# A change to a kernel

A Trainium2 kernel in Tile. Each change is traced through the code before it is run; then its result is given, and at the end why.

## The inputs

From the reference program:

~~~python
D_MODEL = 2048
BATCH = 1
SEQ = 256
DEPTH = 1
N_MEM = 256
NORM_EPS = 1e-6
SSD_WIDTH = D_MODEL // 2
SSD_HEAD_DIM = 64
SSD_HEADS = SSD_WIDTH // SSD_HEAD_DIM
SSD_GROUPS = 2
SSD_HEADS_PER_GROUP = SSD_HEADS // SSD_GROUPS
SSD_STATE = 128
SSD_CONV = 4
SSD_CHUNK = 128
SSD_CONV_DIM = SSD_WIDTH + 2 * SSD_GROUPS * SSD_STATE
SSD_IN = SSD_WIDTH + SSD_CONV_DIM + SSD_HEADS
RWKV_WIDTH = D_MODEL - SSD_WIDTH
RWKV_HEAD_DIM = 64
RWKV_HEADS = RWKV_WIDTH // RWKV_HEAD_DIM
RWKV_DECAY_RANK = 96
RWKV_AAA_RANK = 96
RWKV_GATE_RANK = 256
RWKV_IN = 3 * RWKV_WIDTH + RWKV_DECAY_RANK + RWKV_AAA_RANK + RWKV_GATE_RANK
RWKV_LN_EPS = 64e-5
MIX_WIDTH = SSD_WIDTH + RWKV_WIDTH
D_IN = SSD_IN + RWKV_IN
XATTN_HEADS = 4
XATTN_HEAD_DIM = D_MODEL // XATTN_HEADS
D_FF = 4 * D_MODEL
kernel_name = "hymba_ssd_rwkv7_memxattn_block"
~~~

The reference program's inputs, by name, type and shape:

~~~text
x: float32 [1, 256, 2048]
mem: float32 [1, 256, 2048]
norm_mix_g: float32 [1, 2048]
w_in: float32 [1, 2048, 6096]
ssd_conv_w: float32 [1, 4, 1, 1536]
ssd_conv_b: float32 [1, 1536]
ssd_dt_bias: float32 [1, 16]
ssd_a_log: float32 [1, 16]
ssd_d: float32 [1, 16]
ssd_norm_g: float32 [1, 1024]
rwkv_mu: float32 [1, 3520]
rwkv_w0: float32 [1, 1024]
rwkv_w2: float32 [1, 96, 1024]
rwkv_a0: float32 [1, 1024]
rwkv_a2: float32 [1, 96, 1024]
rwkv_g2: float32 [1, 256, 1024]
rwkv_k_k: float32 [1, 1024]
rwkv_k_a: float32 [1, 1024]
rwkv_r_k: float32 [1, 16, 64]
rwkv_ln_w: float32 [1, 1024]
rwkv_ln_b: float32 [1, 1024]
w_out: float32 [1, 2048, 2048]
norm_x_g: float32 [1, 2048]
norm_mem_g: float32 [1, 2048]
xattn_wq: float32 [1, 2048, 2048]
xattn_wk: float32 [1, 2048, 2048]
xattn_wv: float32 [1, 2048, 2048]
xattn_wo: float32 [1, 2048, 2048]
norm_ffn_g: float32 [1, 2048]
ffn_w1: float32 [1, 2048, 8192]
ffn_w2: float32 [1, 8192, 2048]
final_norm_g: float32 [2048]
~~~

## The kernel

This version passes the check below. Parts that the changes do not touch are left out, as marked.

~~~python
import math
from contextlib import ExitStack
import numpy as np
import concourse.bass as bass
import concourse.tile as tile
from concourse import mybir
from concourse._compat import with_exitstack
from concourse.masks import make_identity
F32 = mybir.dt.float32
F32R = mybir.dt.float32r
AF = mybir.ActivationFunctionType
ALU = mybir.AluOpType
PSUM = bass.MemoryType.PSUM
DRAM = bass.MemoryType.DRAM
P = 128
T = 256
D = 2048
KT = 16
EPS = 1e-6
LN_EPS = 64e-5
DECAY = math.exp(-0.5)
C = 32
NCH = T // C
COLS = {}
NCOL = 0
# ... lines 26 to 34 left out
UNITS = (
# ... lines 36 to 58 left out
def trunk(ctx, tc, xT, memT, cpack, w_in, w2, a2, g2, w_out, wq, wk, wv, wo, w1, w2f, outT):
    nc = tc.nc
    mm = nc.tensor.matmul
    act = nc.scalar.activation
    V = nc.vector
    pool = lambda name, **kw: ctx.enter_context(tc.tile_pool(name=name, **kw))
    cp = pool("cp", bufs=1)
    big = pool("big", bufs=1)
    wp = pool("wp", bufs=1)
    tp = pool("tp", bufs=2)
# ... lines 69 to 71 left out
    def small():
        return sm.tile([P, 512], F32, name="sm")
    def temp():
        return tp.tile([P, T], F32, name="t", bufs=NT)
    ident = cp.tile([P, P], F32, name="ident")
    make_identity(nc, ident)
    ones = cp.tile([P, P], F32, name="ones")
    nc.gpsimd.memset(ones, 1.0)
    bones = cp.tile([P, P], F32, name="bones")
# ... lines 81 to 83 left out
    tri = cp.tile([P, P], F32, name="tri")
    nc.gpsimd.affine_select(out=tri, in_=ones, pattern=[[1, P]], compare_op=ALU.is_ge, fill=0.0, base=0, channel_multiplier=-1)
    mask = cp.tile([P, 2, C], F32, name="mask")
# ... lines 87 to 90 left out
    sel = cp.tile([P, 4 * P], F32R, name="sel")
# ... lines 92 to 94 left out
    sel16 = cp.tile([P, 16], F32R, name="sel16")
# ... lines 96 to 98 left out
    parts = cp.tile([P, T], F32R, name="parts")
    nc.gpsimd.memset(parts.bitcast(F32), 0.0)
    nrt, csp = parts, parts
    rst = cp.tile([P, T], F32, name="rst")
    V.memset(rst, 1.0)
    V.memset(rst.rearrange("p (c t) -> p c t", t=C)[:, :, 0:1], 0.0)
    epsc = cp.tile([P, 2], F32, name="epsc")
    V.memset(epsc[:, 0:1], EPS)
    V.memset(epsc[:, 1:2], LN_EPS)
    warm = cp.tile([P, 1], F32, name="warm")
    act(warm, epsc[:, 0:1], AF.Sqrt)
    pk = cp.tile([P, NCOL], F32, name="pk")
    nc.sync.dma_start(pk, cpack)
    def col(name, i=0):
        return pk[:, COLS[name][0] + i:COLS[name][0] + i + 1]
    def span(t, name, n=None):
        o, k = COLS[name]
        return t[:, o:o + (n or k)]
    pk2 = cp.tile([P, NCOL], F32, name="pk2")
    cv0, cv1 = COLS["conv0"][0], COLS["conv_b"][0] + 12
# ... lines 119 to 124 left out
    ka1 = cp.tile([P, 8], F32, name="ka1")
    V.tensor_scalar(ka1, span(pk2, "k_a"), -1.0, 1.0, ALU.mult, ALU.add)
    def col2(name, i=0):
        return pk2[:, COLS[name][0] + i:COLS[name][0] + i + 1]
    def split(hi, lo, src, scale=None, hi_engine=None):
        if scale is None:
            nc.scalar.copy(hi, src)
            V.tensor_tensor(lo, src, hi.bitcast(F32), ALU.subtract)
        else:
            act(hi, src, AF.Copy, scale=scale)
            V.scalar_tensor_tensor(lo, src, scale, hi.bitcast(F32), ALU.mult, ALU.subtract)
    spare = [None, 0]
    def fetch(w_half, shape):
        n = shape[0] * shape[1]
        raw = wp.tile([P, 1024], F32, name="raw", bufs=RAW)
        nc.sync.dma_start(raw[:, :n], w_half)
        return raw
    def load_half(w_half, shape, raw=None):
        if raw is None:
            with tc.high_priority():
                raw = fetch(w_half, shape)
        spare[1] += 1
        if spare[0] and spare[1] % 4 > 1:
            hi, lo = (x[:, spare[1] % 2] for x in spare[0])
        else:
            hi = wp.tile([P, 1024], F32R, name="hi", bufs=HI)
            lo = wp.tile([P, 1024], F32R, name="lo", bufs=HI)
        n = shape[0] * shape[1]
        with tc.high_priority():
            split(hi[:, :n], lo[:, :n], raw[:, :n])
        return tuple(x[:, :n].rearrange("p (k f) -> p k f", k=shape[0]) for x in (hi, lo))
    def unit(w_u, m, xh, xl, raws=(None, None), interleaved=False):
        halves = [load_half(w_u[:, h * 8 * m:(h + 1) * 8 * m], (8, m), raws[h]) for h in range(2)]
        ps = acc.tile([P, 512], F32, name="acc")
        for h, (wh, wl) in enumerate(halves):
            for j in range(8):
                mm(ps[:m, :T], wh[:, j], xh[:, 8 * h + j], start=h + j == 0, stop=False)
                mm(ps[:m, :T], wh[:, j], xl[:, 8 * h + j], start=False, stop=False)
                if interleaved:
                    mm(ps[:m, :T], wl[:, j], xh[:, 8 * h + j], start=False, stop=h * j == 7)
                if j == 5:
                    beside(PER / 4)
            for j in range(0 if interleaved else 8):
                mm(ps[:m, :T], wl[:, j], xh[:, 8 * h + j], start=False, stop=h * j == 7)
            beside(PER / 4)
        return ps
    def pair_tiles(tag):
        return (big.tile([P, KT, T], F32R, name=f"{tag}hi", tag=f"{tag}hi"),
                big.tile([P, KT, T], F32R, name=f"{tag}lo", tag=f"{tag}lo"))
    def square_into(sq, src, first):
        if first:
            act(sq, src, AF.Square)
        else:
            t = temp()
            act(t, src, AF.Square)
            nc.gpsimd.tensor_tensor(sq, sq, t, ALU.add)
    def rstd_tokens(sq, width, name):
        ps = small()
        for i in range(2):
            for k, q in enumerate(sq):
                mm(ps[:, i:i + 1], q[:, i * P:(i + 1) * P], ones[:, 0:1], start=k == 0, stop=k == len(sq) - 1)
        r = cp.tile([P, 2], F32, name=f"rt_{name}")
        act(r, ps[:, 0:2], AF.Sqrt, bias=epsc[:, 0:1], scale=1.0 / width)
        V.reciprocal(r, r)
        return r
    def over_partitions(r, name, copy=True):
        dg = temp()
        ps = small()
        for i in range(2):
            V.tensor_scalar(dg[:, i * P:(i + 1) * P], ident, r[:, i:i + 1], None, ALU.mult)
            mm(ps[:, i * P:(i + 1) * P], ones, dg[:, i * P:(i + 1) * P], start=True, stop=True)
        if not copy:
            return ps[:, :T]
        b = cp.tile([P, T], F32, name="rb", bufs=3)
        nc.scalar.copy(b, ps[:, :T])
        return b
    ah, al = pair_tiles("A")
    xr = big.tile([P, KT, T], F32, name="xr", tag="Bhi")
    uoff, off = [], 0
    for _, _, m in UNITS:
        uoff.append(off)
        off += P * KT * m
    done = set()
    streams = []
    def beside(part):
        for st_ in streams:
            st_[1] = min(st_[1] + part * st_[2], CAP)
            st_[4] = max(st_[4] - 1, 0)
            while st_[1] > 0 and st_[4] == 0:
                if st_[3] is not None and st_[3] not in done:
                    break
                st_[3] = None
                try:
                    x = next(st_[0])
                except StopIteration:
                    streams.remove(st_)
                    break
                if isinstance(x, tuple):
                    st_[3] = x
                elif isinstance(x, int):
                    st_[4] = x
                else:
                    st_[1] -= x
    def finish(st_):
        while st_ in streams:
            beside(PER / 4)
    def stream(gen, share):
        st_ = [gen, 0.0, share, None, 0]
        streams.append(st_)
        return st_
    def in_half(n, h):
        m = UNITS[n][2]
        return w_in[uoff[n]:uoff[n] + P * KT * m].rearrange("(p c) -> p c", p=P)[:, h * 8 * m:(h + 1) * 8 * m], (8, m)
    def in_unit(n):
        m = UNITS[n][2]
        w_u = w_in[uoff[n]:uoff[n] + P * KT * m].rearrange("(p c) -> p c", p=P)
        return unit(w_u, m, ah, al, (raws[:2], (raws[2], None), (None, None))[min(n, 2)], n == 0)
    raws = []
    x4 = xr.rearrange("p (q k) t -> p q (k t)", q=4)
    for q in range(4):
        nc.sync.dma_start(x4[:, q], xT[:, 4 * q * T:(4 * q + 4) * T])
        if q != 2:
            raws.append(fetch(*in_half(q // 3, q % 3)))
    sx = big.tile([P, 4, 4 * T], F32, name="sx", tag="X16")
    for q in range(4):
        for kt in range(4 * q, 4 * q + 4):
            split(ah[:, kt], al[:, kt], xr[:, kt], col("g_mix", kt))
    for q in range(4):
        act(sx[:, q], x4[:, q], AF.Square)
        if q % 2:
            V.tensor_tensor(sx[:, q], sx[:, q - 1], sx[:, q], ALU.add)
    first = in_unit(0)
    rb = over_partitions(rstd_tokens([sx[:, q, k * T:(k + 1) * T] for q in (1, 3) for k in range(4)], D, "mix"), "mix")
    def shifted(out, ps, name, i, m):
        u = tp.tile([P, T], F32, name="u")
        mu = col(name, i)[:m]
        with tc.high_priority():
            V.tensor_tensor(u[:m], ps[:m, :T], rb[:m], ALU.mult)
            if len(out.shape) == 2:
                act(out, u[:m], AF.Copy, scale=col2(name, i)[:m])
                V.scalar_tensor_tensor(out[:, 1:], u[:m, :T - 1], mu, out[:, 1:], ALU.mult, ALU.add)
            else:
                w = tp.tile([P, T], F32, name="u")
                act(w, u, AF.Copy, scale=col2(name, i))
                V.scalar_tensor_tensor(w[:, 1:], u[:, :T - 1], mu, w[:, 1:], ALU.mult, ALU.add)
                nc.scalar.copy(out, w.rearrange("p (c t) -> p c t", c=NCH))
    lo4 = big.tile([P, 2, T], F32, name="lo4", tag="s4c")
    pw, pa = lo4[:, 0], lo4[:, 1]
    pg = cp.tile([P, 2, T], F32, name="pg")
    dtp = cp.tile([P, T], F32, name="dtp")
    H16 = slice(96, 112)
    ar = big.tile([P, 8, NCH, 2, C], F32, name="ar", tag="Bhi")
    bk = big.tile([P, 8, NCH, 2, C], F32, name="bk", tag="Blo")
    rx = big.tile([P, 16 * T + 8 * NCH], F32, name="rx", tag="X16")
    vtok = rx[:, :8 * T].rearrange("p (i c) -> p i c", i=2)
    pp = rx[:, 8 * T:].rearrange("p (q c t) -> p q c t", q=8, c=NCH)
    yt = rx[:, 8 * T:16 * T].rearrange("p (i c) -> p i c", i=2)
    vb = big.tile([P, 8, T], F32, name="vb", tag="vb")
    tw = big.tile([P, 3, C, C], F32, name="tw", tag="x12")
    w2a2 = big.tile([P, 2, 1024], F32, name="w2a2", tag="Z8")
    nc.gpsimd.dma_start(w2a2[:96, 0], w2)
    nc.gpsimd.dma_start(w2a2[:96, 1], a2)
    HH = (slice(0, 64), slice(64, 128))
    xc = zs = None
    def fill(n):
        nonlocal xc, zs
        kind, i, m = UNITS[n]
        ps = first if n == 0 else in_unit(n)
        if kind == "lw":
            u = tp.tile([P, T], F32, name="u")
            V.tensor_tensor(u[:112], ps[:112, :T], rb[:112], ALU.mult)
            V.tensor_scalar(dtp[H16], u[H16], col("dt_bias")[H16], None, ALU.add)
            act(pw[:96], u[:96], AF.Copy, scale=col2("mu_pw")[:96])
            V.scalar_tensor_tensor(pw[:96, 1:], u[:96, :T - 1], col("mu_pw")[:96], pw[:96, 1:], ALU.mult, ALU.add)
            act(pw[:96], pw[:96], AF.Tanh)
        elif kind == "la":
            shifted(pa[:96], ps, "mu_pa", 0, 96)
        elif kind == "lg":
            shifted(pg[:, i], ps, "mu_pg", i, P)
            act(pg[:, i], pg[:, i], AF.Tanh, scale=0.5)
            V.tensor_scalar(pg[:, i], pg[:, i], 0.5, 0.5, ALU.mult, ALU.add)
        elif kind in "krv":
            shifted({"k": ar[:, i, :, 0], "r": ar[:, i, :, 1], "v": vb[:, i]}[kind], ps, "mu_" + kind, i, P)
        elif kind == "xbc":
            if xc is None:
                xc = big.tile([P, 12, T], F32, name="xc", tag="x12")
            with tc.high_priority():
                V.tensor_tensor(xc[:, i], ps[:, :T], rb, ALU.mult)
        else:
            if zs is None:
                zs = big.tile([P, 8, T], F32, name="zs", tag="Z8")
            with tc.high_priority():
                V.scalar_tensor_tensor(zs[:, i], ps[:, :T], 0.5, rb, ALU.mult, ALU.mult)
        done.add((kind, i))
    pend = cp.tile([P, NCH, 8], F32, name="pend")
    nts_d = dram.tile([8, 2, NCH, C, C], F32, name="nts_d")
    inv_d = dram.tile([8, 2, NCH, C, C], F32, name="inv_d")
    inv_v = inv_d.rearrange("p h c s t -> h c s p t")
    neg = cp.tile([P, 1], F32, name="neg")
    V.memset(neg, -0.5)
    def chunks(x):
        return x.rearrange("p (c t) -> p c t", c=NCH)
    def lora(w, p, src):
        ps = small()
        mm(ps[:, :T], w2a2[:96, w, p * P:(p + 1) * P], src[:96], start=True, stop=True)
        return ps
    def over_heads(tot, half):
        pst = small()
        for i in range(2):
            nc.tensor.transpose(pst[0:8, i * P:(i + 1) * P], tot[:, i * 8:i * 8 + 8], ident)
        nc.scalar.copy(nrt[0:8], pst[0:8, :T])
        V.tensor_tensor(nrt[32:40], pst[0:8, :T], nrt[0:8].bitcast(F32), ALU.subtract)
        def one(q):
            psb = small()
            mm(psb[:, :T], sel[0:40, q * P:(q + 1) * P], nrt[0:40], start=True, stop=True)
            return psb[:, :T]
        return one
    y2 = []
    ma = big.tile([P, 8, NCH, 2 * C], F32, name="ma", tag="K16")
    def rwkv():
# ... lines 345 to 347 left out
        for p in range(8):
            b, k = bk[:, p, :, p % 2], bk[:, p, :, 1 - p % 2]
            yield STEPS['o']
            ps = lora(0, p, pw)
# ... lines 352 to 368 left out
            yield ("r", p)
            V.tensor_tensor(ar[:, p, :, 1], ar[:, p, :, 1], pp[:, p, :, 1:], ALU.mult)
            yield 0.4
        for half in range(2):
            ssp = small()
            for p in range(4 * half, 4 * half + 4):
                yield ("k", p)
                k = bk[:, p, :, 1 - p % 2]
                t = temp()
                act(chunks(t), ar[:, p, :, 0], AF.Square, scale=col("k_k", p))
# ... lines 379 to 384 left out
            nr = tp.tile([P, 16], F32, name="nr")
# ... lines 386 to 422 left out
    def values():
        t = [None] * 8
        for p in range(9):
            if p < 8:
                yield ("v", p)
                yield STEPS['g']
                vv = vb[:, p]
                pst = small()
                for i in range(2):
                    nc.tensor.transpose(pst[:, i * P:(i + 1) * P], vv[:, i * P:(i + 1) * P], ident)
                nc.scalar.copy(vtok[:, :, p * P:(p + 1) * P], pst[:, :T].rearrange("p (i c) -> p i c", i=2))
                t[p] = temp()
                V.scalar_tensor_tensor(chunks(t[p]), ar[:, p, :, 1], col("r_k", p), bk[:, p, :, 1 - p % 2], ALU.mult, ALU.mult)
            if p:
                psb = small()
                mm(psb[:, :T], bones, t[p - 1], start=True, stop=True)
                V.tensor_tensor(vb[:, p - 1], vb[:, p - 1], psb[:, :T], ALU.mult)
            yield 0.8
        done.add(("values", 0))
    wx = big.tile([P, 2, 2, 8, 2, 64], F32, name="wx", tag="V16")
    wc, xs_ = wx[:, 0], wx[:, 1]
    nc.gpsimd.memset(xs_, 0.0)
    bki = big.tile([P, 8, 2, 64], F32, name="bki", tag="s4a")
    for hh in range(2):
        nc.gpsimd.tensor_copy(bki[HH[hh], :, hh], ident[HH[hh], HH[hh]].unsqueeze(1).broadcast_to([64, 8, 64]))
    def recurrence():
        yield ("values", 0)
        td = big.tile([P, 2, 4, P], F32, name="td", tag="s4c")
# ... lines 451 to 465 left out
        def bkts(c):
            for g in range(2):
                pst = small()
                for p in range(4):
                    nc.tensor.transpose(pst[:64, p * P:(p + 1) * P], bk[:, 4 * g + p, c].rearrange("p k t -> p (k t)"), ident)
                p4 = pst[:64].rearrange("p (q h j) -> p q h j", q=4, h=2)
                for hh in range(2):
                    nc.scalar.copy(bki[HH[1 - hh], 4 * g:4 * g + 4, hh], p4[:, :, hh])
        pre(0)
        bkts(0)
        for c in range(NCH):
# ... lines 477 to 493 left out
            yield STEPS['j']
            if c < NCH - 1:
                ps = small()
                for p in range(8):
                    for hh in range(2):
                        mm(ps[HH[hh], p * 64:p * 64 + 64], bki[:, p, hh], x[:, p, hh], start=True, stop=True)
                for hh in range(2):
                    h = HH[hh]
# ... lines 502 to 506 left out
            for g in range(2):
                ps = small()
                for p in range(8):
                    q, hh = 4 * g + p // 2, p % 2
                    mm(ps[o, p * 64:p * 64 + 64], w[:, q, hh, C:], x[:, q, hh], start=True, stop=True)
                (V.tensor_copy if g else nc.scalar.copy)(yt[o, c // 4, 512 * g:512 * g + 512], ps[o])
            if c % 4 == 3:
                done.add(("y", c // 4))
            yield 7.0
        done.add(("chain", 0))
    def normed():
        for i in range(2):
# ... lines 519 to 521 left out
            mn, nr = (tp.tile([P, 16], F32, name="nr") for _ in range(2))
# ... lines 523 to 537 left out
        for p in range(8):
# ... lines 539 to 541 left out
            t = temp()
            act(t, pst[:, :T], AF.Identity, scale=col("ln_w", p), bias=col("ln_b", p))
            V.tensor_tensor(vb[:, p], vb[:, p], t, ALU.add)
            gt = tp.tile([P, T], F32, name="u").rearrange("p (k f) -> p k f", k=2)
            nc.gpsimd.dma_start(gt, g2[p].rearrange("p (k f) -> p k f", k=2))
            psg = small()
            for k in range(2):
                mm(psg[:, :T], gt[:, k], pg[:, k], start=k == 0, stop=k == 1)
            V.tensor_tensor(vb[:, p], vb[:, p], psg[:, :T], ALU.mult)
            yield 1.0
        yield ("xbc", 7)
        y2.extend(pair_tiles("A"))
        for p in range(8):
            split(y2[0][:, 8 + p], y2[1][:, 8 + p], vb[:, p])
            yield 0.4
        done.add(("normed", 0))
    def dtemp():
        return tp.tile([P, T], F32, name="s", bufs=NS)
    tok = cp.tile([P, 5, 16], F32, name="tok")
    cs_ = dtp[H16]
    def steps():
        x_ = dtp[H16]
        dt, z_, a_ = (dtemp()[H16] for _ in range(3))
        wa = cp.tile([P, T + 1], F32, name="wa")[H16]
        w_, ea = wa[:, :T], wa[:, T:]
        V.scalar_tensor_tensor(w_, x_, -1.0, x_, ALU.mult, ALU.max)
        V.tensor_scalar(ea, col("a_log")[H16], -1.0, None, ALU.mult)
        act(wa, wa, AF.Exp, scale=-1.0)
        yield STEPS['y']
# ... lines 571 to 573 left out
        V.tensor_tensor(z_, w_, w_, ALU.mult)
        V.tensor_scalar(a_, z_, 1.0 / 19, None, ALU.mult)
        for k in range(17, 1, -2):
            V.scalar_tensor_tensor(a_, a_, 1.0 / k, z_, ALU.add, ALU.mult)
        V.scalar_tensor_tensor(w_, a_, 1.0, w_, ALU.add, ALU.mult)
        V.tensor_scalar(dt, x_, 0.0, None, ALU.max)
        V.scalar_tensor_tensor(dt, w_, 2.0, dt, ALU.mult, ALU.add)
        V.tensor_scalar(w_, dt, ea, -1.0, ALU.mult, ALU.mult)
        for c in range(2):
            k = slice(c * P, (c + 1) * P)
            V.tensor_tensor_scan(cs_[:, k], ones[H16], w_[:, k], 0.0, ALU.mult, ALU.add)
        nc.scalar.copy(csp[96:112], cs_)
        V.tensor_tensor(csp[64:80], cs_, csp[96:112].bitcast(F32), ALU.subtract)
        act(z_[:, :P], cs_[:, :P], AF.Exp, scale=-1.0, bias=cs_[:, P - 1:P])
# ... lines 588 to 594 left out
        nc.tensor.transpose(pst[:, 64:80], z_[:, :P], id16)
        nc.scalar.copy(tok, pst[:, :80].rearrange("p (a h) -> p a h", a=5))
    def convolved():
        for i in range(8):
            yield ("z", i)
            th = dtemp()
            act(th, zs[:, i], AF.Tanh)
            V.scalar_tensor_tensor(zs[:, i], th, 1.0, zs[:, i], ALU.add, ALU.mult)
            yield 0.5
        for kind, i, _ in UNITS:
            if kind == "xbc":
                yield ("xbc", i)
                u = xc[:, i]
                y = dtemp()
                act(y, u, AF.Identity, scale=col2("conv3", i), bias=col2("conv_b", i))
# ... lines 610 to 612 left out
                act(th, y, AF.Tanh)
                V.scalar_tensor_tensor(u, th, 1.0, y, ALU.add, ALU.mult)
                yield 2.0
        done.add(("conv", 0))
    def ssd():
        yield ("conv", 0)
        yh, yl = y2
        gm = big.tile([P, 2, 16, P], F32, name="gm", tag="X16")
        sb = big.tile([P, 16, T], F32, name="sb", tag="V16")
        xdt = sb[:, 0:8].rearrange("p (c q) t -> p c (q t)", c=2)
        xd2 = sb[:, 8:12].rearrange("p q t -> p (q t)")
        sts = sb[:, 12:16].rearrange("p q t -> p (q t)")
        cbm = big.tile([P, 4, P], F32, name="cbm", tag="s4a")
        for c in range(2):
            for g in range(2):
                ps = small()
                mm(ps[:, :P], xc[:, 8 + g, c * P:(c + 1) * P], xc[:, 10 + g, c * P:(c + 1) * P], start=True, stop=True)
                V.tensor_tensor(cbm[:, 2 * c + g], ps[:, :P], tri, ALU.mult)
            for g in range(2):
                ps = small()
                for q in range(4):
                    nc.tensor.transpose(ps[:, q * P:(q + 1) * P], xc[:, 4 * g + q, c * P:(c + 1) * P], ident)
                ps3 = ps.rearrange("p (h i) -> p h i", i=64)
                w8 = slice(512 * g, 512 * g + 512)
# ... lines 637 to 641 left out
        for g in range(2):
            yield STEPS['z']
            ps = small()
            nc.tensor.transpose(ps[:, :P], xc[:, 8 + g, :P], ident)
            bt = dtemp()[:, :P]
            nc.scalar.copy(bt, ps[:, :P])
            yield STEPS['m']
            ps = small()
            mm(ps, bt, xd2[:, 512 * g:512 * g + 512], start=True, stop=True)
            nc.scalar.copy(sts[:, 512 * g:512 * g + 512], ps)
        ys = big.tile([P, 8, T], F32, name="ys", tag="vb")
        sqg = []
        for p in range(8):
            g = p // 4
            ces = []
            for e in range(2):
                h = 2 * p + e
                psb = small()
                mm(psb[:, :T], sel16[64:112, h:h + 1].broadcast_to([48, P]), csp[64:112], start=True, stop=True)
                sg = dtemp().rearrange("p (c l) -> p c l", c=2)
                for c in range(2):
                    V.tensor_scalar(sg[:, c], psb[:, c * P:(c + 1) * P], tok[:, 2 + c, h:h + 1], 0.0, ALU.subtract, ALU.min)
                act(sg, sg, AF.Exp)
                V.tensor_tensor(gm[:, :, h], sg, cbm[:, g:4:2], ALU.mult)
                ce = dtemp()[:, :P]
                act(ce, psb[:, P:T], AF.Exp)
                V.tensor_tensor(ce, ce, xc[:, 10 + g, P:], ALU.mult)
                ces.append(ce)
            yield STEPS['l']
            ps = small()
            for e in range(2):
                h = 2 * p + e
                o = ps[64 * e:64 * e + 64]
                mm(o[:, :P], xdt[:, 0, h * 64:h * 64 + 64], gm[:, 0, h], start=True, stop=True)
                mm(o[:, P:T], xdt[:, 1, h * 64:h * 64 + 64], gm[:, 1, h], start=True, stop=False)
                mm(o[:, P:T], sts[:, h * 64:h * 64 + 64], ces[e], start=False, stop=True)
            y = ys[:, p]
            V.scalar_tensor_tensor(y, xc[:, p], col("ssd_d", p), ps[:, :T], ALU.mult, ALU.add)
            V.tensor_tensor(y, y, zs[:, p], ALU.mult)
            if p % 4 == 0:
                sqg.append(tp.tile([P, T], F32, name="sq"))
            square_into(sqg[g], y, p % 4 == 0)
            yield 2.5
            if p % 4 == 3:
                yield STEPS['p']
                rg = over_partitions(rstd_tokens([sqg[g]], 512, f"g{g}"), f"g{g}")
                for k in range(4 * g, 4 * g + 4):
                    y = ys[:, k]
                    V.scalar_tensor_tensor(y, y, col("ssd_g", k), rg, ALU.mult, ALU.mult)
                    split(yh[:, k], yl[:, k], y)
                    yield 1.0
    def mixers():
        yield from recurrence()
        yield ("normed", 0)
        yield from ssd()
    def memory():
        yield ("chain", 0)
        m2.extend(pair_tiles("B"))
        mr = big.tile([P, 4, 4 * T], F32, name="mr", tag="K16")
        for q in range(4):
            nc.gpsimd.dma_start(mr[:, q], memT[:, 4 * q * T:(4 * q + 4) * T])
        yield 4
        for q in range(4):
            for j in range(4):
                kt = 4 * q + j
                split(m2[0][:, kt], m2[1][:, kt], mr[:, q, j * T:(j + 1) * T], col("g_mem", kt))
                yield 0.4
            act(mr[:, q], mr[:, q], AF.Square)
            if q:
                nc.gpsimd.tensor_tensor(mr[:, 0], mr[:, 0], mr[:, q], ALU.add)
            yield 0.9
        yield STEPS['v']
        m2.append(rstd_tokens([mr[:, 0, k * T:(k + 1) * T] for k in range(4)], D, "mem"))
        yield STEPS['w']
        m2.append(over_partitions(m2[2], "mem"))
    m2 = []
    s_rwkv = stream(rwkv(), 1.0)
    s_val = stream(values(), 1.0)
    for n in range(28):
        fill(n)
        if n == 3:
# ... lines 723 to 725 left out
    stream(normed(), SH[0])
    s_conv = stream(convolved(), SH[1])
    s_mem = stream(memory(), SH[2])
    for n in range(28, len(UNITS)):
        fill(n)
    finish(s_mem)
    mh, ml, rtm, rbm = m2
    kx = big.tile([P, KT, T], F32, name="kx", tag="K16")
    for i in range(16):
        ps = unit(wk[i], P, mh, ml)
        with tc.high_priority():
            V.tensor_tensor(kx[:, i], ps[:, :T], rbm, ALU.mult)
    finish(s_mix)
    yh, yl = y2
    vx = big.tile([P, 2, D], F32, name="vx", tag="V16")
    for cb in range(4):
        pss = [acc.tile([P, 512], F32, name="acc") for _ in range(2)]
        for kg in range(4):
            for h in range(2):
                wh, wl = load_half(wv[cb, kg][:, h * 1024:(h + 1) * 1024], (2, 512))
                for lo in range(2):
                    for j in range(2):
                        kt = 4 * kg + 2 * h + j
                        for i in range(2):
                            tk = slice(i * P, (i + 1) * P)
                            if lo:
                                mm(pss[i], mh[:, kt, tk], wl[:, j], start=False, stop=kt == KT - 1)
                            else:
                                mm(pss[i], mh[:, kt, tk], wh[:, j], start=kt == 0, stop=False)
                                mm(pss[i], ml[:, kt, tk], wh[:, j], start=False, stop=False)
        for i in range(2):
            with tc.high_priority():
                act(vx[:, i, cb * 512:(cb + 1) * 512], pss[i], AF.Copy, scale=rtm[:, i:i + 1])
    x2 = big.tile([P, KT, T], F32, name="x2", tag="X16")
    for q in range(4):
        nc.scalar.dma_start(x2[:, 4 * q:4 * q + 4], xT[:, 4 * q * T:(4 * q + 4) * T].rearrange("p (k t) -> p k t", k=4))
    def residual(ps, i, sq):
        with tc.high_priority():
            V.tensor_tensor(x2[:, i], x2[:, i], ps[:, :T], ALU.add)
        if sq is not None:
            square_into(sq, x2[:, i], i == 0)
    hh_, hl_ = pair_tiles("B")
    sqx = tp.tile([P, T], F32, name="sq")
    for i in range(16):
        ps = unit(w_out[i], P, yh, yl)
        residual(ps, i, sqx)
        split(hh_[:, i], hl_[:, i], x2[:, i], col("g_x", i))
    rtx = rstd_tokens([sqx], D, "x")
    V.tensor_scalar(rtx, rtx, 512 ** -0.5, None, ALU.mult)
    oh, ol = pair_tiles("A")
    qp = big.tile([P, 2, 4, T], F32R, name="qp", tag="Z8")
    kp = big.tile([P, 2, 4, T], F32R, name="kp", tag="vb")
    vp = big.tile([P, 3, 4, T], F32R, name="vp", tag="x12")
    vph, vpl = (vp[:, i].rearrange("p k t -> p (k t)").rearrange("p (i d) -> p i d", i=2) for i in range(2))
    pth, ptl = vp[:, 2, 0:2], vp[:, 2, 2:4]
    def exact(out, parts):
        n = len(parts)
        for i, (ah_, al_, bh_, bl_) in enumerate(parts):
            mm(out, ah_, bh_, start=i == 0, stop=False)
            mm(out, ah_, bl_, start=False, stop=False)
            mm(out, al_, bh_, start=False, stop=i == n - 1)
    def attend():
        for h in range(4):
            for j in range(4):
                split(kp[:, 0, j], kp[:, 1, j], kx[:, 4 * h + j])
                yield STEPS['q']
            yield ("q", 4 * h + 3)
            yield STEPS['r']
            pr = big.tile([P, 2, T], F32, name="pr", tag="s4c")
            pss = small()
            mx = tp.tile([P, 6], F32, name="mx")
            for i in range(2):
                tk = slice(i * P, (i + 1) * P)
                exact(pss[:, i * T:(i + 1) * T], [(qp[:, 0, j, tk], qp[:, 1, j, tk], kp[:, 0, j], kp[:, 1, j]) for j in range(4)])
            done.add(("s", h))
            V.reduce_max(mx[:, 0:2], pss.rearrange("p (i m) -> p i m", i=2), axis=mybir.AxisListType.X)
            V.scalar_tensor_tensor(mx[:, 2:4], mx[:, 0:2], -1.0, rtx, ALU.mult, ALU.mult)
            for i in range(2):
                act(pr[:, i], pss[:, i * T:(i + 1) * T], AF.Exp, scale=rtx[:, i:i + 1], bias=mx[:, 2 + i:3 + i], accum_out=mx[:, 4 + i:5 + i])
            V.reciprocal(mx[:, 4:6], mx[:, 4:6])
            for i in range(2):
                V.tensor_scalar(pr[:, i], pr[:, i], mx[:, 4 + i:5 + i], None, ALU.mult)
            for i in range(2):
                split(vph[:, i], vpl[:, i], vx[:, i, 512 * h:512 * h + 512])
                if h < 3:
                    yield STEPS['s']
            pst = small()
            for i in range(2):
                for k in range(2):
                    nc.tensor.transpose(pst[:, k * T + i * P:k * T + (i + 1) * P], pr[:, i, k * P:(k + 1) * P], ident)
            split(pth, ptl, pst.rearrange("p (k t) -> p k t", k=2))
            if h < 3:
                yield STEPS['t']
            for j in range(4):
                d = 4 * h + j
                dj = slice(j * P, (j + 1) * P)
                pso = small()
                exact(pso[:, :T], [(vph[:, k, dj], vpl[:, k, dj], pth[:, k], ptl[:, k]) for k in range(2)])
                split(oh[:, d], ol[:, d], pso[:, :T])
                if h < 3:
                    yield STEPS['u']
    s_att = stream(attend(), 1.0)
    for i in range(16):
        ps = unit(wq[i], P, hh_, hl_)
        while i % 4 == 0 and i and ("s", i // 4 - 1) not in done:
            beside(PER / 4)
        with tc.high_priority():
            split(qp[:, 0, i % 4], qp[:, 1, i % 4], ps[:, :T])
        done.add(("q", i))
    finish(s_att)
    hh_, hl_ = pair_tiles("B")
    sqx = tp.tile([P, T], F32, name="sq")
    for i in range(16):
        ps = unit(wo[i], P, oh, ol)
        residual(ps, i, sqx)
        split(hh_[:, i], hl_[:, i], x2[:, i], col("g_ffn", i))
    rbf = over_partitions(rstd_tokens([sqx], D, "ffn"), "ffn")
    spare[0] = [big.tile([P, 2, 1024], F32R, name=f"w{g}", tag=g) for g in ("vb", "Z8")]
    ahead = [big.tile([P, 2, 2048], F32, name=f"w{g}", tag=g) for g in ("K16", "V16")]
    turn = [0]
    def whole(w_u):
        raw = ahead[turn[0] // 2 % 2][:, turn[0] % 2]
        turn[0] += 1
        with tc.high_priority():
            nc.sync.dma_start(raw, w_u)
        return raw[:, :1024], raw[:, 1024:]
    sqx = tp.tile([P, T], F32, name="sq")
    for q in range(4):
        fh, fl = pair_tiles("A")
        for j in range(16):
            ps = unit(w1[16 * q + j], P, hh_, hl_, whole(w1[16 * q + j]))
            t = temp()
            V.scalar_tensor_tensor(t, ps[:, :T], 0.0, rbf, ALU.max, ALU.mult)
            act(t, t, AF.Square)
            split(fh[:, j], fl[:, j], t)
        for i in range(16):
            ps = unit(w2f[q, i], P, fh, fl, whole(w2f[q, i]))
            residual(ps, i, sqx if q == 3 and i < KT - 1 else None)
            if q == 3:
                if i == KT - 1:
                    last = temp()
                    act(last, x2[:, i], AF.Square)
                act(x2[:, i], x2[:, i], AF.Copy, scale=col("g_fin", i))
    rps = over_partitions(rstd_tokens([sqx, last], D, "fin"), "fin", copy=False)
    for i, n in ((0, 1), (1, 1), (2, 2), (4, 2), (6, 2), (8, 2), (10, 2), (12, 2), (14, 2)):
        V.tensor_tensor(x2[:, i:i + n], x2[:, i:i + n], rps.unsqueeze(1).broadcast_to([P, n, T]), ALU.mult)
        nc.sync.dma_start(outT[:, i * T:(i + n) * T], x2[:, i:i + n])
RAW, HI, NT, NS = 3, 2, 6, 4
PER, SH, CAP = 4.6, (1.0, 0.5, 0.5), 12.0
STEPS = {'a': 0, 'b': 4, 'c': 0, 'd': 3, 'e': 0, 'f': 4, 'g': 8, 'h': 2, 'i': 1, 'j': 2, 'k': 2, 'l': 6, 'm': 8, 'n': 2, 'o': 6, 'p': 3, 'q': 1, 'r': 1, 's': 4, 't': 4, 'u': 1, 'v': 4, 'w': 8, 'x': 4, 'y': 6, 'z': 4}
def lay_out(a):
    f = np.ascontiguousarray
    chan = lambda v: np.asarray(v).reshape(-1, P).T
    w = {k: np.asarray(v) for k, v in a.items()}
    tiles = lambda m: f(m.reshape(-1, KT, P, m.shape[1] // P, P).transpose(0, 3, 2, 1, 4).reshape(-1, m.shape[1] // P, P, KT * P))
    xt = lambda v: f(v[0].T.reshape(KT, P, T).transpose(1, 0, 2).reshape(P, KT * T))
    pk = np.zeros((P, NCOL), w["x"].dtype)
    def put(name, cols):
        o, k = COLS[name]
        pk[:, o:o + k] = cols
    def ranks(name, v):
        o, _ = COLS[name]
        pk[:v.size, o] = v
    for n, k in (("g_mix", "norm_mix_g"), ("g_mem", "norm_mem_g"), ("g_x", "norm_x_g"), ("g_ffn", "norm_ffn_g"),
                 ("conv_b", "ssd_conv_b"), ("w0", "rwkv_w0"), ("a0", "rwkv_a0"), ("k_k", "rwkv_k_k"), ("k_a", "rwkv_k_a"),
                 ("ln_w", "rwkv_ln_w"), ("ln_b", "rwkv_ln_b"), ("ssd_g", "ssd_norm_g")):
# ... lines 892 to 905 left out
    wi = w["w_in"][0]
    w_in = np.concatenate([wi[:, c].reshape(KT, P, len(c)).transpose(1, 0, 2).reshape(-1) for c in unit_columns()])
    g2 = w["rwkv_g2"][0].reshape(2, P, 8, P).transpose(2, 1, 0, 3).reshape(8, P, 2 * P)
    wv = w["xattn_wv"][0].reshape(4, 4, P, 4, 512).transpose(3, 0, 2, 1, 4).reshape(4, 4, P, 2048)
    return [xt(w["x"]), xt(w["mem"]), pk, f(w_in), f(w["rwkv_w2"][0]), f(w["rwkv_a2"][0]), f(g2),
            tiles(w["w_out"][0])[0], tiles(w["xattn_wq"][0])[0], tiles(w["xattn_wk"][0])[0], f(wv), tiles(w["xattn_wo"][0])[0],
            tiles(w["ffn_w1"][0])[0], tiles(w["ffn_w2"][0])]
def kernel(**inputs):
    import concourse.bacc as bacc
    from concourse.bass_utils import run_bass_kernel_spmd
    nc = bacc.Bacc("TRN2", target_bir_lowering=False, num_devices=1)
    arrays, aps = {}, []
    for i, a in enumerate(lay_out(inputs)):
        arrays[f"in{i}"] = a
        aps.append(nc.dram_tensor(f"in{i}", a.shape, mybir.dt.from_np(a.dtype), kind="ExternalInput").ap())
    out = nc.dram_tensor("out", (P, KT * T), F32, kind="ExternalOutput").ap()
# ... lines 922 to 927 left out
~~~

## The check

Each version is built for the chip and then run in the instruction-level simulator with its race detector on. The run must end, and the outputs must be finite and agree with the reference within bounds. A version can fail by a data race, a semaphore race, a deadlock, NaN or inf, wrong values, a read of memory that it has not written, or a refusal by the build. The simulator fills memory that was never written with NaN and refuses most reads of bytes that still belong to an earlier tile. Tile gives a tile its slot at its first write; tiles of one tag take their slots in the order in which the code first writes them, while other ready work may be reordered; a deadlock over slots is found when the kernel is built.

## Change 1, to the kernel above

~~~diff
--- before.py
+++ after.py
@@ -153,24 +153,29 @@
         with tc.high_priority():
             split(hi[:, :n], lo[:, :n], raw[:, :n])
         return tuple(x[:, :n].rearrange("p (k f) -> p k f", k=shape[0]) for x in (hi, lo))
-    def unit(w_u, m, xh, xl, raws=(None, None), interleaved=False):
+    def unit(w_u, m, x, raws=(None, None), interleaved=False):
         halves = [load_half(w_u[:, h * 8 * m:(h + 1) * 8 * m], (8, m), raws[h]) for h in range(2)]
         ps = acc.tile([P, 512], F32, name="acc")
         for h, (wh, wl) in enumerate(halves):
             for j in range(8):
-                mm(ps[:m, :T], wh[:, j], xh[:, 8 * h + j], start=h + j == 0, stop=False)
-                mm(ps[:m, :T], wh[:, j], xl[:, 8 * h + j], start=False, stop=False)
+                kt = 8 * h + j
+                mm(ps[:m].rearrange("p (s t) -> p s t", s=2), wh[:, j], x[:, :, kt], start=kt == 0, stop=False)
                 if interleaved:
-                    mm(ps[:m, :T], wl[:, j], xh[:, 8 * h + j], start=False, stop=h * j == 7)
+                    mm(ps[:m, :T], wl[:, j], x[:, 0, kt], start=False, stop=kt == 15)
                 if j == 5:
                     beside(PER / 4)
             for j in range(0 if interleaved else 8):
-                mm(ps[:m, :T], wl[:, j], xh[:, 8 * h + j], start=False, stop=h * j == 7)
+                mm(ps[:m, :T], wl[:, j], x[:, 0, 8 * h + j], start=False, stop=h * j == 7)
             beside(PER / 4)
         return ps
-    def pair_tiles(tag):
-        return (big.tile([P, KT, T], F32R, name=f"{tag}hi", tag=f"{tag}hi"),
-                big.tile([P, KT, T], F32R, name=f"{tag}lo", tag=f"{tag}lo"))
+    def joined(ps, m=P):
+        t = tp.tile([P, T], F32, name="j", bufs=1)
+        with tc.high_priority():
+            nc.scalar.copy(t[:m], ps[:m, T:])
+            V.tensor_tensor(t[:m], t[:m], ps[:m, :T], ALU.add)
+        return t
+    def pair_tile(tag):
+        return big.tile([P, 2, KT, T], F32R, name=f"{tag}pair", tag=tag)
     def square_into(sq, src, first):
         if first:
             act(sq, src, AF.Square)
@@ -198,8 +203,8 @@
         b = cp.tile([P, T], F32, name="rb", bufs=3)
         nc.scalar.copy(b, ps[:, :T])
         return b
-    ah, al = pair_tiles("A")
-    xr = big.tile([P, KT, T], F32, name="xr", tag="Bhi")
+    a_ = pair_tile("A")
+    xr = big.tile([P, KT, T], F32, name="xr", tag="B")
     uoff, off = [], 0
     for _, _, m in UNITS:
         uoff.append(off)
@@ -238,7 +243,7 @@
     def in_unit(n):
         m = UNITS[n][2]
         w_u = w_in[uoff[n]:uoff[n] + P * KT * m].rearrange("(p c) -> p c", p=P)
-        return unit(w_u, m, ah, al, (raws[:2], (raws[2], None), (None, None))[min(n, 2)], n == 0)
+        return unit(w_u, m, a_, (raws[:2], (raws[2], None), (None, None))[min(n, 2)], n == 0)
     raws = []
     x4 = xr.rearrange("p (q k) t -> p q (k t)", q=4)
     for q in range(4):
@@ -248,7 +253,7 @@
     sx = big.tile([P, 4, 4 * T], F32, name="sx", tag="X16")
     for q in range(4):
         for kt in range(4 * q, 4 * q + 4):
-            split(ah[:, kt], al[:, kt], xr[:, kt], col("g_mix", kt))
+            split(a_[:, 0, kt], a_[:, 1, kt], xr[:, kt], col("g_mix", kt))
     for q in range(4):
         act(sx[:, q], x4[:, q], AF.Square)
         if q % 2:
@@ -259,7 +264,7 @@
         u = tp.tile([P, T], F32, name="u")
         mu = col(name, i)[:m]
         with tc.high_priority():
-            V.tensor_tensor(u[:m], ps[:m, :T], rb[:m], ALU.mult)
+            V.tensor_tensor(u[:m], joined(ps, m)[:m], rb[:m], ALU.mult)
             if len(out.shape) == 2:
                 act(out, u[:m], AF.Copy, scale=col2(name, i)[:m])
                 V.scalar_tensor_tensor(out[:, 1:], u[:m, :T - 1], mu, out[:, 1:], ALU.mult, ALU.add)
@@ -273,8 +278,8 @@
     pg = cp.tile([P, 2, T], F32, name="pg")
     dtp = cp.tile([P, T], F32, name="dtp")
     H16 = slice(96, 112)
-    ar = big.tile([P, 8, NCH, 2, C], F32, name="ar", tag="Bhi")
-    bk = big.tile([P, 8, NCH, 2, C], F32, name="bk", tag="Blo")
+    arbk = big.tile([P, 2, 8, NCH, 2, C], F32, name="arbk", tag="B")
+    ar, bk = arbk[:, 0], arbk[:, 1]
     rx = big.tile([P, 16 * T + 8 * NCH], F32, name="rx", tag="X16")
     vtok = rx[:, :8 * T].rearrange("p (i c) -> p i c", i=2)
     pp = rx[:, 8 * T:].rearrange("p (q c t) -> p q c t", q=8, c=NCH)
@@ -292,7 +297,7 @@
         ps = first if n == 0 else in_unit(n)
         if kind == "lw":
             u = tp.tile([P, T], F32, name="u")
-            V.tensor_tensor(u[:112], ps[:112, :T], rb[:112], ALU.mult)
+            V.tensor_tensor(u[:112], joined(ps, 112)[:112], rb[:112], ALU.mult)
             V.tensor_scalar(dtp[H16], u[H16], col("dt_bias")[H16], None, ALU.add)
             act(pw[:96], u[:96], AF.Copy, scale=col2("mu_pw")[:96])
             V.scalar_tensor_tensor(pw[:96, 1:], u[:96, :T - 1], col("mu_pw")[:96], pw[:96, 1:], ALU.mult, ALU.add)
@@ -309,12 +314,12 @@
             if xc is None:
                 xc = big.tile([P, 12, T], F32, name="xc", tag="x12")
             with tc.high_priority():
-                V.tensor_tensor(xc[:, i], ps[:, :T], rb, ALU.mult)
+                V.tensor_tensor(xc[:, i], joined(ps), rb, ALU.mult)
         else:
             if zs is None:
                 zs = big.tile([P, 8, T], F32, name="zs", tag="Z8")
             with tc.high_priority():
-                V.scalar_tensor_tensor(zs[:, i], ps[:, :T], 0.5, rb, ALU.mult, ALU.mult)
+                V.scalar_tensor_tensor(zs[:, i], joined(ps), 0.5, rb, ALU.mult, ALU.mult)
         done.add((kind, i))
     pend = cp.tile([P, NCH, 8], F32, name="pend")
     nts_d = dram.tile([8, 2, NCH, C, C], F32, name="nts_d")
@@ -550,9 +555,9 @@
             V.tensor_tensor(vb[:, p], vb[:, p], psg[:, :T], ALU.mult)
             yield 1.0
         yield ("xbc", 7)
-        y2.extend(pair_tiles("A"))
+        y2.append(pair_tile("A"))
         for p in range(8):
-            split(y2[0][:, 8 + p], y2[1][:, 8 + p], vb[:, p])
+            split(y2[0][:, 0, 8 + p], y2[0][:, 1, 8 + p], vb[:, p])
             yield 0.4
         done.add(("normed", 0))
     def dtemp():
@@ -616,7 +621,7 @@
         done.add(("conv", 0))
     def ssd():
         yield ("conv", 0)
-        yh, yl = y2
+        y_, = y2
         gm = big.tile([P, 2, 16, P], F32, name="gm", tag="X16")
         sb = big.tile([P, 16, T], F32, name="sb", tag="V16")
         xdt = sb[:, 0:8].rearrange("p (c q) t -> p c (q t)", c=2)
@@ -688,7 +693,7 @@
                 for k in range(4 * g, 4 * g + 4):
                     y = ys[:, k]
                     V.scalar_tensor_tensor(y, y, col("ssd_g", k), rg, ALU.mult, ALU.mult)
-                    split(yh[:, k], yl[:, k], y)
+                    split(y_[:, 0, k], y_[:, 1, k], y)
                     yield 1.0
     def mixers():
         yield from recurrence()
@@ -696,7 +701,7 @@
         yield from ssd()
     def memory():
         yield ("chain", 0)
-        m2.extend(pair_tiles("B"))
+        m2.append(pair_tile("B"))
         mr = big.tile([P, 4, 4 * T], F32, name="mr", tag="K16")
         for q in range(4):
             nc.gpsimd.dma_start(mr[:, q], memT[:, 4 * q * T:(4 * q + 4) * T])
@@ -704,7 +709,7 @@
         for q in range(4):
             for j in range(4):
                 kt = 4 * q + j
-                split(m2[0][:, kt], m2[1][:, kt], mr[:, q, j * T:(j + 1) * T], col("g_mem", kt))
+                split(m2[0][:, 0, kt], m2[0][:, 1, kt], mr[:, q, j * T:(j + 1) * T], col("g_mem", kt))
                 yield 0.4
             act(mr[:, q], mr[:, q], AF.Square)
             if q:
@@ -713,7 +718,7 @@
         yield STEPS['v']
         m2.append(rstd_tokens([mr[:, 0, k * T:(k + 1) * T] for k in range(4)], D, "mem"))
         yield STEPS['w']
-        m2.append(over_partitions(m2[2], "mem"))
+        m2.append(over_partitions(m2[1], "mem"))
     m2 = []
     s_rwkv = stream(rwkv(), 1.0)
     s_val = stream(values(), 1.0)
@@ -729,14 +734,15 @@
     for n in range(28, len(UNITS)):
         fill(n)
     finish(s_mem)
-    mh, ml, rtm, rbm = m2
+    m_, rtm, rbm = m2
+    mh, ml = m_[:, 0], m_[:, 1]
     kx = big.tile([P, KT, T], F32, name="kx", tag="K16")
     for i in range(16):
-        ps = unit(wk[i], P, mh, ml)
+        ps = unit(wk[i], P, m_)
         with tc.high_priority():
-            V.tensor_tensor(kx[:, i], ps[:, :T], rbm, ALU.mult)
+            V.tensor_tensor(kx[:, i], joined(ps), rbm, ALU.mult)
     finish(s_mix)
-    yh, yl = y2
+    y_, = y2
     vx = big.tile([P, 2, D], F32, name="vx", tag="V16")
     for cb in range(4):
         pss = [acc.tile([P, 512], F32, name="acc") for _ in range(2)]
@@ -761,18 +767,19 @@
         nc.scalar.dma_start(x2[:, 4 * q:4 * q + 4], xT[:, 4 * q * T:(4 * q + 4) * T].rearrange("p (k t) -> p k t", k=4))
     def residual(ps, i, sq):
         with tc.high_priority():
-            V.tensor_tensor(x2[:, i], x2[:, i], ps[:, :T], ALU.add)
+            for s in range(2):
+                V.tensor_tensor(x2[:, i], x2[:, i], ps[:, s * T:(s + 1) * T], ALU.add)
         if sq is not None:
             square_into(sq, x2[:, i], i == 0)
-    hh_, hl_ = pair_tiles("B")
+    h_ = pair_tile("B")
     sqx = tp.tile([P, T], F32, name="sq")
     for i in range(16):
-        ps = unit(w_out[i], P, yh, yl)
+        ps = unit(w_out[i], P, y_)
         residual(ps, i, sqx)
-        split(hh_[:, i], hl_[:, i], x2[:, i], col("g_x", i))
+        split(h_[:, 0, i], h_[:, 1, i], x2[:, i], col("g_x", i))
     rtx = rstd_tokens([sqx], D, "x")
     V.tensor_scalar(rtx, rtx, 512 ** -0.5, None, ALU.mult)
-    oh, ol = pair_tiles("A")
+    o_ = pair_tile("A")
     qp = big.tile([P, 2, 4, T], F32R, name="qp", tag="Z8")
     kp = big.tile([P, 2, 4, T], F32R, name="kp", tag="vb")
     vp = big.tile([P, 3, 4, T], F32R, name="vp", tag="x12")
@@ -821,24 +828,24 @@
                 dj = slice(j * P, (j + 1) * P)
                 pso = small()
                 exact(pso[:, :T], [(vph[:, k, dj], vpl[:, k, dj], pth[:, k], ptl[:, k]) for k in range(2)])
-                split(oh[:, d], ol[:, d], pso[:, :T])
+                split(o_[:, 0, d], o_[:, 1, d], pso[:, :T])
                 if h < 3:
                     yield STEPS['u']
     s_att = stream(attend(), 1.0)
     for i in range(16):
-        ps = unit(wq[i], P, hh_, hl_)
+        ps = unit(wq[i], P, h_)
         while i % 4 == 0 and i and ("s", i // 4 - 1) not in done:
             beside(PER / 4)
         with tc.high_priority():
-            split(qp[:, 0, i % 4], qp[:, 1, i % 4], ps[:, :T])
+            split(qp[:, 0, i % 4], qp[:, 1, i % 4], joined(ps))
         done.add(("q", i))
     finish(s_att)
-    hh_, hl_ = pair_tiles("B")
+    h_ = pair_tile("B")
     sqx = tp.tile([P, T], F32, name="sq")
     for i in range(16):
-        ps = unit(wo[i], P, oh, ol)
+        ps = unit(wo[i], P, o_)
         residual(ps, i, sqx)
-        split(hh_[:, i], hl_[:, i], x2[:, i], col("g_ffn", i))
+        split(h_[:, 0, i], h_[:, 1, i], x2[:, i], col("g_ffn", i))
     rbf = over_partitions(rstd_tokens([sqx], D, "ffn"), "ffn")
     spare[0] = [big.tile([P, 2, 1024], F32R, name=f"w{g}", tag=g) for g in ("vb", "Z8")]
     ahead = [big.tile([P, 2, 2048], F32, name=f"w{g}", tag=g) for g in ("K16", "V16")]
@@ -851,15 +858,15 @@
         return raw[:, :1024], raw[:, 1024:]
     sqx = tp.tile([P, T], F32, name="sq")
     for q in range(4):
-        fh, fl = pair_tiles("A")
+        f_ = pair_tile("A")
         for j in range(16):
-            ps = unit(w1[16 * q + j], P, hh_, hl_, whole(w1[16 * q + j]))
+            ps = unit(w1[16 * q + j], P, h_, whole(w1[16 * q + j]))
             t = temp()
-            V.scalar_tensor_tensor(t, ps[:, :T], 0.0, rbf, ALU.max, ALU.mult)
+            V.scalar_tensor_tensor(t, joined(ps), 0.0, rbf, ALU.max, ALU.mult)
             act(t, t, AF.Square)
-            split(fh[:, j], fl[:, j], t)
+            split(f_[:, 0, j], f_[:, 1, j], t)
         for i in range(16):
-            ps = unit(w2f[q, i], P, fh, fl, whole(w2f[q, i]))
+            ps = unit(w2f[q, i], P, f_, whole(w2f[q, i]))
             residual(ps, i, sqx if q == 3 and i < KT - 1 else None)
             if q == 3:
                 if i == KT - 1:
~~~

### Trace

1. Hunks in order.
- `unit`: one operand `x`; the `wh` matmul streams `x[:, :, kt]` into `ps[:m]` viewed as (2, 256); the `wl` matmul stays on `ps[:m, :T]`.
- `joined`: new `tp` tag `j`, [128, 256] F32, one buffer; ScalarE copy, then a VectorE add.
- `pair_tile`: [128, 2, 16, 256] F32R, tags `A` and `B`, replacing four tags.
- `a_`, `xr` (tag `B`), `in_unit`, the first splits: renamed.
- `shifted`, `lw`, `xbc`, `z`, `kx`, `qp`, FFN w1: read `joined(ps)`.
- `arbk`: one tile in `B`; `ar` and `bk` are views.
- `y2` has one entry and `m2` three; `ssd`, `memory` and the trunk unpack them.
- `residual`: two adds. `h_`, `o_`, `f_`: renamed pairs.

2. Is the wide matmul legal? The moving operand is [128, 2, 256], 512 elements, with inner step 1 and half step 16*256 = 4096 elements, inside a 16-bit step. The output is 512 fp32 = 2048 B, one bank exactly. "The Trainium skill: TensorE" gives 128×512 as the moving maximum. The partition comes from dim 0 in both patterns. F32R at 512 columns is also what `mm(pss[i], mh[:, kt, tk], wh[:, j], ...)` issues.

3. Accumulation in `unit`, non-interleaved. At h=0, j=0, kt=0, start is True: bits are cleared and all 512 columns written. At kt=1..7 both halves add. The eight `wl` matmuls then add to columns 0..255, whose bits are set. At h=1, kt=8..15 does the same, and the last `wl` has `h*j == 7`. For unit 0, interleaved, `wl` at kt=0 follows the start matmul and adds; at kt=15 it stops. The sum left is wh·xh + wl·xh, and the sum right is wh·xl. Left plus right equals the old three-term sum, with only the rounding order changed.

4. Columns 256..511 never see a matmul carrying `stop=True`. Does their read go wrong? "The Trainium skill: PSUM" states that `last_mm` behaves as 0x0 and was measured without effect. The final stop also falls in the same bank and quadrants. The values are complete at that point, since the last `wh` matmul precedes the last `wl` on the same in-order matmul stream.

5. `joined`: `nc.scalar.copy(t[:m], ps[:m, T:])` reads PSUM on ScalarE. `V.tensor_tensor(t[:m], t[:m], ps[:m, :T], ALU.add)` has one PSUM input and one SBUF input, so the limit of one PSUM tensor on VectorE holds. Do the two engines collide in the bank? The add reads `t`, which the copy writes, so Tile orders them. PE reuse of the bank waits for both readers through the `acc` tile's release. For m=112, rows 0..111 are written, and `joined(ps, 112)[:112]` reads just those; m=96 is alike. Consumers such as `joined(ps)` with `rb` start in quadrant 0.

6. Slot `j`, one buffer: can it lock? Each call is followed directly by its only reader: `u` in `shifted` and in `lw`, `xc`, `zs`, `kx`, both instructions of the `qp` split, or `t` in FFN. No stream body calls `joined`, and `beside` runs inside `unit`, before the call. So tile n+1's first write waits only for reader n, which precedes it in code. Reader n may want a `t` slot in FFN, and that slot is freed by the split of an earlier unit. No edge leads from there to a later `joined`.

7. `residual`: `ps[:, s * T:(s + 1) * T]` for s=0, 1 gives columns 0..255 and 256..511. Both adds are on VectorE with `x2[:, i]` in and out; Tile places the wait for the read-after-write. `square_into` follows both.

8. Tag `B`. `xr` is [128, 16, 256] = 16 KiB in a 32 KiB slot. The next tenant is `arbk`, 2*8*8*2*32*4 = 32768 B. Its first write now waits for every read of `xr`, even for `bk`, which formerly had `Blo`. Do those reads depend on `arbk`? They are `split(a_[:, 0, kt], ...)` and `act(sx[:, q], x4[:, q], AF.Square)`, which need only DMA and `col`. They stand earlier in the code, so no cycle arises.

9. Next in `B` is `m_`, written after `("chain", 0)`. The visible `ar`/`bk` readers, in `values`, `rwkv` and `bkts`, come before it. Then `h_` waits for the wk and wv matmuls, which are earlier in the code. The second `h_` waits for the wq units, also earlier. Parts of `rwkv`, `recurrence` and `normed` are left out; an old read of `ar` or `bk` after the pair would already have met `Bhi` and `Blo`, since `split` wrote both halves together.

10. Tag `A`: `a_`, then `y_`, `o_`, `f_` four times. `split` always wrote hi and lo side by side, so joining them moves no first write. At q=1, `f_` is first written after w1 unit 16, and waits for w2f q=0 i=15, which is earlier. `UNITS` is left out, but its relation to `("xbc", 7)` is unaltered, as both old A tiles had the same wait.

11. Are the halves filled before the wide read? `a_`: kt 0..15 all split before `in_unit(0)`. `y_`: 8..15 in `normed`, 0..7 in `ssd`, then `finish(s_mix)`. `m_`: 4q+j covers 0..15 before `finish(s_mem)`. `h_`: i 0..15. `o_`: d 0..15 by the end of `finish(s_att)`. `f_`: j 0..15. Each split writes index 0 and index 1.

12. Names. `m2` is [pair, rtm, rbm], and `m2[1]` is the rstd result at that moment. `mh, ml = m_[:, 0], m_[:, 1]` serve wv as [P, 16, 256]. `y_, = y2` unpacks one entry. `a_` inside `steps` is local there, so `in_unit` keeps the trunk's.

13. Space, in bytes.
- `big`: 32768*2 + 16640 + 8192 + 12288 + 8192 + 16384*2 + 4096*2 = 151808.
- `wp`: 7*4096 = 28672.
- `tp`: 6144 + 2048 + 4096 + 2048 + 128 + 64 + the new 1024 = 15552.
- Visible `cp` without `pk` and `pk2`: about 14592.

The sum is 210624 against about 208 KiB, leaving about 2,300. `COLS` is left out; the visible names suggest about 242 columns, or 2*968 = 1936 B, leaving roughly 430. Any small tile in the left-out lines would take from that. The total cannot be closed exactly, but the printed lines do not exceed the limit.

14. Weighing. No race, stale read or slot cycle follows from the printed code, and the arithmetic is preserved. The riskiest new access is the ScalarE read of `ps[:m, T:]`, closed by the kt=0 matmul covering all 512 columns with start and by the add's dependence on `t`. The residual doubt is the 1 KiB for `j` in a nearly full SBUF. The forecast is a pass.

Verdict before the run: it passes the check (chance of passing: 84 in 100).

### Result

The version passed the check. It also gave the right result on a Trainium2 chip.

## Why change 1 passed

A near version was refused by the build:

~~~text
ValueError: Not enough space for pool "tp" with 18.1875 kb per partition, max_allocated=0 in MemoryType.SB. There was 15.40625 kb per partition left
  Pool allocated at kernel.py:64
  line 930, in kernel: trunk(tc, *aps, out)
~~~

From that version to this one:

~~~diff
--- before.py
+++ after.py
@@ -160,5 +160,5 @@
             for j in range(8):
                 kt = 8 * h + j
-                mm(ps[:m].rearrange("p (s t) -> p s t", s=2), wh[:, j], x[:, :, kt], start=kt == 0, stop=kt == 15)
+                mm(ps[:m].rearrange("p (s t) -> p s t", s=2), wh[:, j], x[:, :, kt], start=kt == 0, stop=False)
                 if interleaved:
                     mm(ps[:m, :T], wl[:, j], x[:, 0, kt], start=False, stop=kt == 15)
@@ -170,5 +170,5 @@
         return ps
     def joined(ps, m=P):
-        t = tp.tile([P, T], F32, name="j", bufs=4)
+        t = tp.tile([P, T], F32, name="j", bufs=1)
         with tc.high_priority():
             nc.scalar.copy(t[:m], ps[:m, T:])
~~~

The tightest place is SBUF space. The change adds a tag to `tp`: `t = tp.tile([P, T], F32, name="j", bufs=1)`, 256 × 4 = 1024 B per partition. The `tp` tags then total 6144 for `t`, 2048 for `u`, 4096 for `s`, 2048 for `sq`, 128 for `nr`, 64 for padded `mx` and 1024 for `j`: 15552 B, or 15.1875 KiB.

The near version has `bufs=4` on the same line, three more buffers, so 18.1875 KiB, exactly the message's figure. The message leaves 15.40625 KiB, 15776 B, so one buffer fits with 224 B over and a second would not. The deciding rule is the pool total, from the code and the message.

One buffer holds no cycle: each `joined` result is read right after the call, and no printed stream body calls it. Merging `hi` and `lo` tags moves no bytes, since each pair was two 16 KiB tiles and is one of 32 KiB.

The arithmetic holds because the `start` matmul at `kt == 0` covers all 512 columns and the copy plus add joins both halves. The near version's other difference, `stop=kt == 15`, is not named by the message, and no run shows its effect.

The trace in hindsight. The forecast was right, and step 13 held the deciding count: its 15552 B for `tp` equals the message's 18.1875 KiB less three buffers. Its end is false: "leaving roughly 430". The message gives 15776 − 15552 = 224 B. The result settles the doubt that `j` fits. Steps 3 and 4 counted the accumulation correctly, and step 6 closed the single slot. Steps 9 and 10 leaned partly on left-out lines of `rwkv`, `recurrence`, `normed` and `UNITS`; the pass shows no slot deadlock there.

To carry over. When a change adds a tag to a pool in a nearly full SBUF, multiply its tile bytes by its `bufs` and compare the pool total with what the other pools leave. With a single buffer, also check that each tile's readers precede the next first write.
